# MoE expert pipeline: start of the expert sequence reordered on the tensor engine, with the alpha-times-x seed of the output banks split in two

A Trainium2 kernel in raw Bass, reviewed for correctness before it was run.

## The reference

~~~python
import math
import jax, jax.numpy as jnp
from jax import lax
import numpy as np
D_MODEL = 1024
BATCH = 1
SEQ = 256
DEPTH = 2
DN_ALPHA = (2 * DEPTH) ** 0.25
DN_BETA = (8 * DEPTH) ** -0.25
LN_EPS = 1e-5
CONV_WIDTH = D_MODEL // 2
CONV_GROUPS = 8
CONV_TAPS = 3
LRU_WIDTH = D_MODEL // 2
LRU_HEADS = 8
LRU_HEAD_DIM = LRU_WIDTH // LRU_HEADS
LRU_CONV_TAPS = 4
LRU_C = 8.0
L0_IN_COLS = 3 * CONV_WIDTH + 2 * LRU_WIDTH
N_HEADS = 16
HEAD_DIM = 64
N_KV_GROUPS = 4
HEADS_PER_GROUP = N_HEADS // N_KV_GROUPS
KV_WIDTH = N_KV_GROUPS * HEAD_DIM
CMP_STRIDE = 16
CMP_BLOCK = 2 * CMP_STRIDE
CMP_HIDDEN = 256
SEL_BLOCK = 64
N_SEL = 16
WINDOW = 512
Q_BLOCK = 128
ROPE_THETA = 10000.0
L1_IN_COLS = N_HEADS * HEAD_DIM + 6 * KV_WIDTH + 3 * N_HEADS
FORCE = 1e4
NEG = -1e30
TINY = 1e-30
N_GROUPS = 4
EXPERTS_PER_GROUP = 8
N_EXPERTS = N_GROUPS * EXPERTS_PER_GROUP
TOP_K = 2
EXPERT_FF = 512
MOE_BLOCK = 256
kernel_name = "hybrid_conv_rglru_nsa_hiermoe_deepnorm"
F32 = jnp.float32
def _layernorm(x, g, b):
    xf = x.astype(F32)
    mu = jnp.mean(xf, -1, keepdims=True)
    var = jnp.mean(jnp.square(xf - mu), -1, keepdims=True)
    y = (xf - mu) * lax.rsqrt(var + LN_EPS)
    return (y * g.astype(F32) + b.astype(F32)).astype(x.dtype)
def _causal_dwconv(x, w):
    taps, S = w.shape[0], x.shape[1]
    xp = jnp.pad(x, ((0, 0), (taps - 1, 0), (0, 0)))
    y = xp[:, 0:S] * w[0]
    for k in range(1, taps):
        y = y + xp[:, k:k + S] * w[k]
    return y
def _rglru(xc, w_a, b_a, w_x, b_x, lam):
    Bn, S, C = xc.shape
    xh = xc.reshape(Bn, S, LRU_HEADS, LRU_HEAD_DIM)
    r = jax.nn.sigmoid((jnp.einsum('bshi,hij->bshj', xh, w_a).reshape(Bn, S, C) + b_a).astype(F32))
    i = jax.nn.sigmoid((jnp.einsum('bshi,hij->bshj', xh, w_x).reshape(Bn, S, C) + b_x).astype(F32))
    log_a = -LRU_C * r * jax.nn.softplus(-lam.astype(F32))
    a = jnp.exp(log_a)
    mult = jnp.sqrt(jnp.maximum(-jnp.expm1(2.0 * log_a), 0.0))
    u = mult * i * xc.astype(F32)
    def comb(left, right):
        a1, b1 = left
        a2, b2 = right
        return a1 * a2, a2 * b1 + b2
    _, h = lax.associative_scan(comb, (a, u), axis=1)
    return h.astype(xc.dtype)
def _even_mixer(x, w_in, conv_w, lru_conv_w, lru_conv_b, w_a, b_a, w_x, b_x, lam, w_out):
    z = x @ w_in
    W = CONV_WIDTH
    bg, cg, hc, gate, xl = jnp.split(z, [W, 2 * W, 3 * W, 3 * W + LRU_WIDTH], axis=-1)
    y_conv = bg * _causal_dwconv(cg * hc, conv_w)
    xc = _causal_dwconv(xl, lru_conv_w) + lru_conv_b
    y_lru = _rglru(xc, w_a, b_a, w_x, b_x, lam) * jax.nn.gelu(gate)
    return jnp.concatenate([y_conv, y_lru], axis=-1) @ w_out
def _rope(x, cos, sin):
    xf = x.astype(F32)
    x1, x2 = jnp.split(xf, 2, axis=-1)
    c = cos[None, :, None, :]
    s = sin[None, :, None, :]
    return jnp.concatenate([x1 * c - x2 * s, x2 * c + x1 * s], axis=-1).astype(x.dtype)
def _masked_softmax(s, mask):
    s = jnp.where(mask, s, NEG)
    s = s - jnp.max(s, axis=-1, keepdims=True)
    p = jnp.exp(s) * mask
    return p / jnp.maximum(jnp.sum(p, axis=-1, keepdims=True), TINY)
def _compress(k, pe, w1, w2):
    Bn, S, G, dk = k.shape
    ch = k.reshape(Bn, S // CMP_STRIDE, CMP_STRIDE, G, dk)
    blocks = jnp.concatenate([ch[:, :-1], ch[:, 1:]], axis=2)
    blocks = blocks + pe[None, None, :, None, :]
    flat = blocks.transpose(0, 1, 3, 2, 4).reshape(Bn, blocks.shape[1], G, CMP_BLOCK * dk)
    return jax.nn.gelu(flat @ w1) @ w2
def _nsa_mixer(x, w_in, cmp_k_pe, cmp_k_w1, cmp_k_w2, cmp_v_pe, cmp_v_w1, cmp_v_w2, w_out):
    Bn, S, _ = x.shape
    G, R, dk = N_KV_GROUPS, HEADS_PER_GROUP, HEAD_DIM
    z = x @ w_in
    qd = N_HEADS * HEAD_DIM
    cuts = [qd + j * KV_WIDTH for j in range(7)]
    q, kc, vc, ks, vs, kw, vw, gl = jnp.split(z, cuts, axis=-1)
    q = q.reshape(Bn, S, N_HEADS, dk)
    kc, vc, ks, vs, kw, vw = [t.reshape(Bn, S, G, dk) for t in (kc, vc, ks, vs, kw, vw)]
    pos = jnp.arange(S, dtype=F32)
    inv = ROPE_THETA ** (-jnp.arange(0, dk, 2, dtype=F32) / dk)
    ang = pos[:, None] * inv[None, :]
    cos, sin = jnp.cos(ang), jnp.sin(ang)
    q = _rope(q, cos, sin)
    kc = _rope(kc, cos, sin)
    ks = _rope(ks, cos, sin)
    kw = _rope(kw, cos, sin)
    gates = jax.nn.sigmoid(gl.astype(F32)).reshape(Bn, S, G, R, 3)
    kcmp = _compress(kc, cmp_k_pe, cmp_k_w1, cmp_k_w2)
    vcmp = _compress(vc, cmp_v_pe, cmp_v_w1, cmp_v_w2)
    n_cmp = kcmp.shape[1]
    n_slc = S // SEL_BLOCK
    n_top = min(N_SEL, n_slc)
    ksb = ks.reshape(Bn, n_slc, SEL_BLOCK, G, dk).transpose(0, 3, 1, 2, 4)
    vsb = vs.reshape(Bn, n_slc, SEL_BLOCK, G, dk).transpose(0, 3, 1, 2, 4)
    kwp = jnp.pad(kw, ((0, 0), (WINDOW, 0), (0, 0), (0, 0)))
    vwp = jnp.pad(vw, ((0, 0), (WINDOW, 0), (0, 0), (0, 0)))
    c_start = jnp.arange(n_cmp) * CMP_STRIDE
    j_idx = jnp.arange(n_slc)
    j_start = j_idx * SEL_BLOCK
    overlap = ((c_start[:, None] < j_start[None, :] + SEL_BLOCK)
               & (c_start[:, None] + CMP_BLOCK > j_start[None, :])).astype(F32)
    scale = HEAD_DIM ** -0.5
    bidx = jnp.arange(Bn)[:, None, None, None]
    gidx = jnp.arange(G)[None, :, None, None]
    def block(qi):
        qs = qi * Q_BLOCK
        t = qs + jnp.arange(Q_BLOCK)
        qb = lax.dynamic_slice_in_dim(q, qs, Q_BLOCK, 1).reshape(Bn, Q_BLOCK, G, R, dk)
        gb = lax.dynamic_slice_in_dim(gates, qs, Q_BLOCK, 1)
        s_c = jnp.einsum('bqgrd,bcgd->bgrqc', qb, kcmp).astype(F32) * scale
        m_c = (c_start + CMP_BLOCK - 1)[None, :] <= t[:, None]
        p_c = _masked_softmax(s_c, m_c)
        o_c = jnp.einsum('bgrqc,bcgd->bqgrd', p_c.astype(x.dtype), vcmp)
        imp = jnp.einsum('bgrqc,cj->bgqj', p_c, overlap)
        bt = t // SEL_BLOCK
        forced = ((j_idx[None, :] == 0) | (j_idx[None, :] == bt[:, None])
                  | (j_idx[None, :] == bt[:, None] - 1))
        future = j_idx[None, :] > bt[:, None]
        imp = jnp.where(forced, FORCE, jnp.where(future, -FORCE, imp))
        _, sel = lax.top_k(imp, n_top)
        ksel = ksb[bidx, gidx, sel]
        vsel = vsb[bidx, gidx, sel]
        s_s = jnp.einsum('bqgrd,bgqnkd->bgrqnk', qb, ksel).astype(F32) * scale
        kpos = sel[..., None] * SEL_BLOCK + jnp.arange(SEL_BLOCK)
        m_s = (kpos <= t[None, None, :, None, None]).reshape(Bn, G, 1, Q_BLOCK, n_top * SEL_BLOCK)
        p_s = _masked_softmax(s_s.reshape(Bn, G, R, Q_BLOCK, n_top * SEL_BLOCK), m_s)
        p_s = p_s.reshape(Bn, G, R, Q_BLOCK, n_top, SEL_BLOCK).astype(x.dtype)
        o_s = jnp.einsum('bgrqnk,bgqnkd->bqgrd', p_s, vsel)
        kwb = lax.dynamic_slice_in_dim(kwp, qs, WINDOW + Q_BLOCK, 1)
        vwb = lax.dynamic_slice_in_dim(vwp, qs, WINDOW + Q_BLOCK, 1)
        wpos = qs - WINDOW + jnp.arange(WINDOW + Q_BLOCK)
        m_w = ((wpos[None, :] <= t[:, None]) & (wpos[None, :] > t[:, None] - WINDOW)
               & (wpos[None, :] >= 0))
        s_w = jnp.einsum('bqgrd,bkgd->bgrqk', qb, kwb).astype(F32) * scale
        p_w = _masked_softmax(s_w, m_w).astype(x.dtype)
        o_w = jnp.einsum('bgrqk,bkgd->bqgrd', p_w, vwb)
        o = gb[..., 0:1] * o_c + gb[..., 1:2] * o_s + gb[..., 2:3] * o_w
        return o.astype(x.dtype).reshape(Bn, Q_BLOCK, N_HEADS * dk)
    out = lax.map(block, jnp.arange(S // Q_BLOCK))
    out = out.transpose(1, 0, 2, 3).reshape(Bn, S, N_HEADS * dk)
    return out @ w_out
def _hier_moe(x, w_rg, b_rg, w_re, b_re, w_gate, w_up, w_down):
    Bn, S, D = x.shape
    T = Bn * S
    xf = x.reshape(T, D)
    tok_ar = jnp.arange(T)
    lg = (xf @ w_rg).astype(F32) + b_rg.astype(F32)
    pg = jax.nn.softmax(lg, axis=-1)
    g_star = jnp.argmax(lg, axis=-1)
    p_grp = pg[tok_ar, g_star][:, None]
    le = ((xf @ w_re).astype(F32) + b_re.astype(F32)).reshape(T, N_GROUPS, EXPERTS_PER_GROUP)
    pe = jax.nn.softmax(le[tok_ar, g_star], axis=-1)
    v, idx = lax.top_k(pe, TOP_K)
    w = p_grp * v / jnp.sum(v, axis=-1, keepdims=True)
    e = g_star[:, None] * EXPERTS_PER_GROUP + idx
    A = T * TOP_K
    e_flat = e.reshape(A)
    w_flat = w.reshape(A)
    tok = jnp.repeat(tok_ar, TOP_K)
    order = jnp.argsort(e_flat)
    e_s, tok_s, w_s = e_flat[order], tok[order], w_flat[order]
    counts = jnp.bincount(e_flat, length=N_EXPERTS)
    starts = jnp.cumsum(counts) - counts
    padded = (counts + MOE_BLOCK - 1) // MOE_BLOCK * MOE_BLOCK
    pad_end = jnp.cumsum(padded)
    pad_start = pad_end - padded
    dest = pad_start[e_s] + jnp.arange(A) - starts[e_s]
    n_blocks = -(-A // MOE_BLOCK) + N_EXPERTS
    P = n_blocks * MOE_BLOCK
    xs = jnp.zeros((P, D), x.dtype).at[dest].set(xf[tok_s])
    block_e = jnp.minimum(jnp.searchsorted(pad_end, jnp.arange(n_blocks) * MOE_BLOCK, side='right'),
                          N_EXPERTS - 1)
    def expert_block(args):
        xb, eb = args
        h = jax.nn.silu(xb @ w_gate[eb]) * (xb @ w_up[eb])
        return h @ w_down[eb]
    ys = lax.map(expert_block, (xs.reshape(n_blocks, MOE_BLOCK, D), block_e)).reshape(P, D)
    y = jnp.zeros((T, D), x.dtype).at[tok_s].add(ys[dest] * w_s[:, None].astype(x.dtype))
    return y.reshape(Bn, S, D)
def _moe_params(key, prefix):
    k = jax.random.split(key, 7)
    D = D_MODEL
    return {
        prefix + "router_group_w": jax.random.normal(k[0], (D, N_GROUPS), F32) * D ** -0.5,
        prefix + "router_group_b": jax.random.normal(k[1], (N_GROUPS,), F32) * 0.01,
        prefix + "router_expert_w": jax.random.normal(k[2], (D, N_EXPERTS), F32) * D ** -0.5,
        prefix + "router_expert_b": jax.random.normal(k[3], (N_EXPERTS,), F32) * 0.01,
        prefix + "expert_w_gate": jax.random.normal(k[4], (N_EXPERTS, D, EXPERT_FF), F32) * D ** -0.5,
        prefix + "expert_w_up": jax.random.normal(k[5], (N_EXPERTS, D, EXPERT_FF), F32) * D ** -0.5,
        prefix + "expert_w_down": jax.random.normal(k[6], (N_EXPERTS, EXPERT_FF, D), F32)
        * (EXPERT_FF ** -0.5 * DN_BETA),
    }
def _ln_params(key, prefix):
    k1, k2 = jax.random.split(key)
    return {prefix + "_g": 1.0 + 0.02 * jax.random.normal(k1, (D_MODEL,), F32),
            prefix + "_b": 0.02 * jax.random.normal(k2, (D_MODEL,), F32)}
def setup_inputs(seed: int = 0) -> dict:
    key = jax.random.key(seed)
    ks = jax.random.split(key, 32)
    D = D_MODEL
    p = {}
    p["x"] = jax.random.normal(ks[0], (BATCH, SEQ, D), F32)
    p["l0_w_in"] = jax.random.normal(ks[1], (D, L0_IN_COLS), F32) * D ** -0.5
    p["l0_conv_w"] = jax.random.normal(ks[2], (CONV_TAPS, CONV_WIDTH), F32) * CONV_TAPS ** -0.5
    p["l0_lru_conv_w"] = jax.random.normal(ks[3], (LRU_CONV_TAPS, LRU_WIDTH), F32) * LRU_CONV_TAPS ** -0.5
    p["l0_lru_conv_b"] = jax.random.normal(ks[4], (LRU_WIDTH,), F32) * 0.01
    p["l0_lru_w_a"] = jax.random.normal(ks[5], (LRU_HEADS, LRU_HEAD_DIM, LRU_HEAD_DIM), F32) * LRU_HEAD_DIM ** -0.5
    p["l0_lru_b_a"] = jax.random.normal(ks[6], (LRU_WIDTH,), F32) * 0.01
    p["l0_lru_w_x"] = jax.random.normal(ks[7], (LRU_HEADS, LRU_HEAD_DIM, LRU_HEAD_DIM), F32) * LRU_HEAD_DIM ** -0.5
    p["l0_lru_b_x"] = jax.random.normal(ks[8], (LRU_WIDTH,), F32) * 0.01
    u = jax.random.uniform(ks[9], (LRU_WIDTH,), F32, minval=0.9, maxval=0.999)
    a0 = u ** (1.0 / LRU_C)
    p["l0_lru_lambda"] = jnp.log(a0) - jnp.log1p(-a0)
    p["l0_w_out"] = jax.random.normal(ks[10], (CONV_WIDTH + LRU_WIDTH, D), F32) * (D ** -0.5 * DN_BETA)
    p.update(_ln_params(ks[11], "l0_ln1"))
    p.update(_moe_params(ks[12], "l0_"))
    p.update(_ln_params(ks[13], "l0_ln2"))
    ones_kv = jnp.ones((KV_WIDTH,), F32)
    beta_kv = jnp.full((KV_WIDTH,), DN_BETA, F32)
    col_scale = jnp.concatenate([jnp.ones((N_HEADS * HEAD_DIM,), F32), ones_kv, beta_kv, ones_kv, beta_kv,
                                 ones_kv, beta_kv, jnp.ones((3 * N_HEADS,), F32)])
    p["l1_w_in"] = jax.random.normal(ks[14], (D, L1_IN_COLS), F32) * (D ** -0.5) * col_scale[None, :]
    p["l1_cmp_k_pe"] = jax.random.normal(ks[15], (CMP_BLOCK, HEAD_DIM), F32) * 0.02
    p["l1_cmp_k_w1"] = jax.random.normal(ks[16], (CMP_BLOCK * HEAD_DIM, CMP_HIDDEN), F32) * (CMP_BLOCK * HEAD_DIM) ** -0.5
    p["l1_cmp_k_w2"] = jax.random.normal(ks[17], (CMP_HIDDEN, HEAD_DIM), F32) * CMP_HIDDEN ** -0.5
    p["l1_cmp_v_pe"] = jax.random.normal(ks[18], (CMP_BLOCK, HEAD_DIM), F32) * 0.02
    p["l1_cmp_v_w1"] = jax.random.normal(ks[19], (CMP_BLOCK * HEAD_DIM, CMP_HIDDEN), F32) * (CMP_BLOCK * HEAD_DIM) ** -0.5
    p["l1_cmp_v_w2"] = jax.random.normal(ks[20], (CMP_HIDDEN, HEAD_DIM), F32) * CMP_HIDDEN ** -0.5
    p["l1_w_out"] = jax.random.normal(ks[21], (N_HEADS * HEAD_DIM, D), F32) * (D ** -0.5 * DN_BETA)
    p.update(_ln_params(ks[22], "l1_ln1"))
    p.update(_moe_params(ks[23], "l1_"))
    p.update(_ln_params(ks[24], "l1_ln2"))
    return p
def reference(x,
              l0_w_in, l0_conv_w, l0_lru_conv_w, l0_lru_conv_b, l0_lru_w_a, l0_lru_b_a, l0_lru_w_x,
              l0_lru_b_x, l0_lru_lambda, l0_w_out, l0_ln1_g, l0_ln1_b,
              l0_router_group_w, l0_router_group_b, l0_router_expert_w, l0_router_expert_b,
              l0_expert_w_gate, l0_expert_w_up, l0_expert_w_down, l0_ln2_g, l0_ln2_b,
              l1_w_in, l1_cmp_k_pe, l1_cmp_k_w1, l1_cmp_k_w2, l1_cmp_v_pe, l1_cmp_v_w1, l1_cmp_v_w2,
              l1_w_out, l1_ln1_g, l1_ln1_b,
              l1_router_group_w, l1_router_group_b, l1_router_expert_w, l1_router_expert_b,
              l1_expert_w_gate, l1_expert_w_up, l1_expert_w_down, l1_ln2_g, l1_ln2_b):
    mixers = (
        lambda h: _even_mixer(h, l0_w_in, l0_conv_w, l0_lru_conv_w, l0_lru_conv_b, l0_lru_w_a, l0_lru_b_a,
                              l0_lru_w_x, l0_lru_b_x, l0_lru_lambda, l0_w_out),
        lambda h: _nsa_mixer(h, l1_w_in, l1_cmp_k_pe, l1_cmp_k_w1, l1_cmp_k_w2, l1_cmp_v_pe, l1_cmp_v_w1,
                             l1_cmp_v_w2, l1_w_out),
    )
    norms1 = ((l0_ln1_g, l0_ln1_b), (l1_ln1_g, l1_ln1_b))
    norms2 = ((l0_ln2_g, l0_ln2_b), (l1_ln2_g, l1_ln2_b))
    moes = ((l0_router_group_w, l0_router_group_b, l0_router_expert_w, l0_router_expert_b,
             l0_expert_w_gate, l0_expert_w_up, l0_expert_w_down),
            (l1_router_group_w, l1_router_group_b, l1_router_expert_w, l1_router_expert_b,
             l1_expert_w_gate, l1_expert_w_up, l1_expert_w_down))
    for layer in range(DEPTH):
        x = _layernorm(DN_ALPHA * x + mixers[layer](x), *norms1[layer])
        x = _layernorm(DN_ALPHA * x + _hier_moe(x, *moes[layer]), *norms2[layer])
    return x
_drawn_inputs = setup_inputs
def setup_inputs(seed=0):
    import zlib
    import numpy as np
    out = dict(_drawn_inputs(seed))
    spreads = {}
    factors = {'l0_lru_conv_b': 7.359,
     'l0_lru_b_a': 64.0,
     'l0_lru_b_x': 64.0,
     'l0_router_group_b': 8.0,
     'l0_router_expert_b': 25.598,
     'l1_cmp_k_pe': 31.119,
     'l1_cmp_k_w1': 5.682,
     'l1_cmp_k_w2': 4.39,
     'l1_cmp_v_pe': 23.327,
     'l1_router_group_b': 64.0,
     'l1_router_expert_b': 31.259,
     'l1_ln2_g': 8.158,
     'l1_ln2_b': 7.805,
     'l0_ln2_g': 2.708}
    for name, (base, spread) in spreads.items():
        noise = np.random.default_rng([zlib.crc32(name.encode()), seed]).standard_normal(out[name].shape)
        drawn = base * np.exp(spread * noise) if base else spread * noise
        out[name] = __import__('jax').numpy.asarray(drawn.astype(out[name].dtype))
    for name, factor in factors.items():
        out[name] = (out[name] * factor).astype(out[name].dtype)
    return out
~~~

## The kernel before

This version passed the check below.

Parts that the change does not touch are left out, as marked.

~~~python
import concourse.bass as bass
from concourse import mybir
from contextlib import ExitStack
SEQ, D, FF, NE, NG = 256, 1024, 512, 32, 4
CW = 512
KT = D // 128
NT = SEQ // 128
WIN = 64
NSLOT = 2 * SEQ
NPAD = NSLOT + WIN
NWIN = SEQ // WIN
ALPHA = (2 * 2) ** 0.25
LN_EPS = 1e-5
NH, DK, NKV = 16, 64, 4
NBLK = SEQ // 16 - 1
NB = NBLK + 1
SCALE = DK ** -0.5
TINY = 1e-30
RING = 9
GL = 48
L0_COLS = [4 * CW, 3 * CW, CW, 2 * CW, 0]
L0_UNITS = 7
L1_UNITS = 9
MIX_BASE = [0, L0_UNITS + 3 * NE]
EXP_BASE = [L0_UNITS, L0_UNITS + 3 * NE + L1_UNITS]
L1_COLS = [2, 3, 4, 0, 1]
C_ID, C_UP, C_ONE, C_CAUS, C_IOTA, C_EPS, C_ROW, C_ALPHA = 0, 128, 256, 384, 512, 1024, 1025, 1026
N_CONST = 1154
A_ROPE, A_CMPA, A_CMPM, A_OWN, N_ATT = 0, 128, 160, 192, 200
P_CONV, P_LCONV, P_LCB, P_BA, P_BX, P_LAM = 0, 12, 28, 32, 36, 40
N_PARAM = 44
def program(nc, a, out):
    f32, i32, u32 = mybir.dt.float32, mybir.dt.int32, mybir.dt.uint32
    ALU, ACT, AX = mybir.AluOpType, mybir.ActivationFunctionType, mybir.AxisListType
    ctx = ExitStack()
    with ctx:
        def sb(name, shape, dt=f32):
            return ctx.enter_context(nc.sbuf_tensor(name, shape, dt))
        def sem(name):
            return ctx.enter_context(nc.semaphore(name))
# ... lines 41 to 59 left out
        bank = [ctx.enter_context(nc.psum_tensor(f"bank{i}", [128, 512], f32)) for i in range(8)]
# ... lines 61 to 117 left out
        P = w_(2048, 1536).rearrange("p (n s) -> p n s", n=3)
# ... lines 119 to 121 left out
        GB = [2048, 9600]
        S = {n: sem(n) for n in (
# ... lines 124 to 126 left out
            "router_ps gneg_ready gexp_done eneg_ready eexp_done assign_ready pos_ps slot_ready pick_ready "
            "gather_ps gather_act gather_dve rows_ps rows_evac sel_zeroed offs_ready colid_ready xw_ready gu_done gu_evac turn_done "
            "silu_done h_ready down_done y_evac sel_ready sel_half eq_done sc_out dve_step act_step "
            "z1_done z1_evac z1_rope gl_done gT_ready gl_evac kdup_done ct_ps ct_evac blk_zeroed blk_ready cmp1_done cmp1_gelu hc_ps hc_evac cmp2_done "
            "kc_zeroed kc_evac vbd_ready kT_ps kpad_zeroed kpad_ready qT_ps qT_evac sc_cmp pc_sub pc_exp pc_ready pcT_ps pcT_evac "
# ... lines 132 to 136 left out
        UNITS = 24
# ... lines 138 to 142 left out
        GATHER = [0, 1, 7, 2, 3, 0, 1, 7]
        def resid(q, t, h):
            return bank[7 if (q, t, h) == (2, 0, 0) else 2 * t + h][:, :]
        BLOCK_END = [3, 7, 15, 23]
        PT = [ring[:, (MIX_BASE[1] + 5 + i) % RING, :] for i in range(2)]
# ... lines 148 to 168 left out
        def _(sp):
# ... lines 170 to 181 left out
            for L in range(2):
# ... lines 183 to 223 left out
                def expert_loads(e, r):
                    for k, src in enumerate(expert_srcs(L, e)):
                        used = ("gu_done", "gu_done", "down_done")[k]
                        sp.wait_ge(S[used], NE * L + e - 2)
                        load(EXP_BASE[L] + 3 * r + k, src)
                with sp.Fori(0, 9) as i:
                    for r in range(3):
                        e = sp.snap(i * 3 + 3 + r)
# ... lines 232 to 235 left out
                most = sp.value_load(mxi[0:1, 0:1], min_val=0, max_val=SEQ)
                with sp.If(most > WIN):
                    v = ovf[L]
                    sp.wait_ge(S["down_done"], NE * L + NE - 1)
# ... lines 240 to 246 left out
                    again(0)
                    with sp.Fori(1, NE) as e:
                        again(sp.snap(e + 0))
                    sp.wait_ge(v["down"], NE * (NWIN - 1))
# ... lines 251 to 255 left out
        def _(pool):
# ... lines 257 to 265 left out
            for L in range(2):
# ... lines 267 to 306 left out
                pool.wait_ge(S["gather_ps"], 10 * (L + 1))
                pool.wait_ge(S["gather_act"], 5 * (L + 1))
                pool.wait_ge(S["gather_dve"], 5 * (L + 1))
                pool.wait_ge(S["pads_zeroed"], 3 + L)
                pool.wait_ge(S["offs_ready"], L + 1)
# ... lines 312 to 314 left out
                window(1, S["xw_ready"])()
                with pool.Fori(2, NE) as e:
                    copy = window(e, S["xw_ready"])
                    pool.wait_ge(S["gu_done"], e + NE * L)
                    copy()
                pool.wait_ge(S["gu_done"], NE * (L + 1))
                most = pool.value_load(mxi[0:1, 0:1], min_val=0, max_val=SEQ)
                with pool.If(most > WIN):
                    with pool.Fori(0, NE) as e:
                        for w in range(1, NWIN):
                            window(e + NE * w, ovf[L]["xw"])()
                            pool.wait_ge(ovf[L]["gu"], e * (NWIN - 1) + w)
        @block.tensor
        def _(pe):
# ... lines 329 to 388 left out
            def mixer1():
# ... lines 390 to 464 left out
                def scores(n):
                    t, x, j, us = unit_of(n)
                    N = 512 // len(us)
# ... lines 468 to 547 left out
                        pe.wait_ge(S["o_evac"], 2)
                        m = n - (UNITS - 4)
                        project_out(1, oT, 0, 0, range(2 * m, 2 * m + 2))
                values(3)
                project_out(1, oT, 0, 1)
                pe.wait_ge(S["o_evac"], 4)
                project_out(1, oT, 1, 0)
                project_out(1, oT, 1, 1)
            def moe(L):
                for t in range(NT):
                    transpose_x(t, S["x_ready"], 4 * L + t + 1)
                    pe.wait_ge(S["router_loaded"], 16 * (L + 1))
                    pe.wait_ge(S["xT_evac"], 4 * (2 * L) + 2 * t + 2)
                    for k in range(KT):
                        last = mm(bank[0][:, 64 * t:64 * t + 36], moe_xT[:, k, 128 * t:128 * t + 128], wr[:, k, :],
                                  start=(k == 0), stop=(k == KT - 1))
                last.then_inc(S["router_ps"], 1)
                am = rt[:, 256:320].rearrange("p (t e) -> p t e", t=NT)
                pe.wait_ge(S["assign_ready"], L + 1)
                mm(bank[1][:, 0:64], upper, am.rearrange("p t e -> p (t e)"), start=True, stop=False)
                mm(bank[1][:, 32:64], ones, am[:, 0, :], start=False, stop=True)
                mm(bank[1][:, 64:96], ones, am[:, 0, :], start=True, stop=False)
                mm(bank[1][:, 64:96], ones, am[:, 1, :], start=False, stop=True).then_inc(S["pos_ps"], 1)
                pe.wait_ge(S["pick_ready"], 2 * L + 1)
                for c in range(KT):
                    for t in range(NT):
                        last = mm(bank[2 + c // 4][:, 128 * (c % 4):128 * (c % 4) + 128], x_tok[:, t, 128 * c:128 * c + 128],
                                  pick[:, t, 0:128], start=(t == 0), stop=(t == NT - 1))
                    if c % 4 == 3:
                        last.then_inc(S["gather_ps"], 1)
                def gather(c):
                    for t in range(NT):
                        last = mm(bank[GATHER[c]][:, 0:384], x_tok[:, t, 128 * c:128 * c + 128], pick[:, t, 128:512],
                                  start=(t == 0), stop=(t == NT - 1))
                    last.then_inc(S["gather_ps"], 1)
                pe.wait_ge(S["pick_ready"], 2 * L + 2)
                gather(0)
                gather(1)
                def gate_up(wg, wu, s, window=xw):
                    for k in range(KT):
                        mm(bank[4][0:64, :], window[:, k, :], wg[:, k, :], start=(k == 0), stop=(k == KT - 1))
                        last = mm(bank[4][64:128, :], window[:, k, :], wu[:, k, :], start=(k == 0), stop=(k == KT - 1))
                    last.then_inc(s, 1)
                def turn(s):
                    for c in range(4):
                        last = tr(bank[5][:, 128 * c:128 * c + 128], gu[:, 128 * c:128 * c + 128], ident)
                    last.then_inc(s, 1)
                def down(wd, hin, s):
                    for k in range(4):
                        mm(bank[6][0:64, :], hin[:, k, :], wd[:, k, 0:512], start=(k == 0), stop=(k == 3))
                        last = mm(bank[6][64:128, :], hin[:, k, :], wd[:, k, 512:1024], start=(k == 0), stop=(k == 3))
                    last.then_inc(s, 1)
                def scatter(s, end=False, extra=False):
                    for t in range(NT):
                        for h in range(2):
                            last = mm(bank[2 * t + h][:, :], sel[h][:, 128 * t:128 * t + 128], yw, start=False, stop=end,
                                      skip_group_check=extra)
                            if end:
                                last.then_inc(S["resid_ps"], 1)
                    if not end:
                        last.then_inc(s, 1)
                def arrive(n0, i, k):
                    pe.wait_ge(full[slot_of(n0)], i * 16 + arrived(n0))
                    return ring[:, slot_of(n0), :].rearrange("p (k c) -> p k c", k=k)
                def expert_in(e, r, i):
                    pe.wait_ge(S["xw_ready"], e + (NE - 1) * L)
                    wg, wu = [arrive(EXP_BASE[L] + 3 * r + k, i, KT) for k in range(2)]
                    gate_up(wg, wu, S["gu_done"])
                def expert_turn(e):
                    pe.wait_ge(S["gu_evac"], e + (NE * L + 1))
                    turn(S["turn_done"])
                def expert_down(e, r, i):
                    pe.wait_ge(S["h_ready"], e + (NE * L + 1))
                    down(arrive(EXP_BASE[L] + 3 * r + 2, i, 4), hT, S["down_done"])
                def expert_out(e, end=False):
                    pe.wait_ge(S["y_evac"], e + (NE * L + 1))
                    pe.wait_ge(S["sel_ready"], e + (NE * L + 1))
                    scatter(S["sc_out"], end)
                pe.wait_ge(S["gather_act"], 5 * L + 1)
                pe.wait_ge(S["gather_dve"], 5 * L + 1)
                gate_up(arrive(EXP_BASE[L], 0, KT), arrive(EXP_BASE[L] + 1, 0, KT), S["gu_done"], xsT[:, :, 0:WIN])
                gather(2)
                gather(3)
                expert_turn(0)
                gather(4)
                pe.wait_ge(S["gather_act"], 5 * L + 2)
                gather(5)
                expert_down(0, 0, 0)
                pe.wait_ge(S["gather_dve"], 5 * L + 2)
                gather(6)
                pe.wait_ge(S["gather_act"], 5 * L + 3)
                gather(7)
                pe.wait_ge(S["gather_dve"], 5 * L + 3)
                pe.wait_ge(S["gather_act"], 5 * L + 4)
                for n in range(2):
                    for c in range(2):
                        for t in range(NT):
                            last = mm(bank[2 + n][:, 256 * c + 128 * t:256 * c + 128 * t + 128],
                                      slotw[:, n, c, t:t + 1].to_broadcast([128, 128]), ident, start=True, stop=True)
                    last.then_inc(S["rows_ps"], 1)
                expert_in(1, 1, 0)
                pe.wait_ge(S["rows_evac"], 2 * (L + 1))
                pe.wait_ge(S["gather_act"], 5 * (L + 1))
                pe.wait_ge(S["gather_dve"], 5 * (L + 1))
                for t in range(NT):
                    for h in range(2):
                        mm(bank[2 * t + h][:, :], alpha, x_tok[:, t, 512 * h:512 * h + 512], start=True, stop=False)
                expert_turn(1)
                expert_out(0)
                expert_in(2, 2, 0)
                expert_down(1, 1, 0)
                expert_turn(2)
                expert_out(1)
                with pe.Fori(0, 9) as i:
                    for r in range(3, 6):
                        expert_in(i * 3 + r, r, i)
                        expert_down(i * 3 + (r - 1), r - 1, i)
                        expert_turn(i * 3 + r)
                        expert_out(i * 3 + (r - 1))
                expert_in(30, 30, 0)
                expert_down(29, 29, 0)
                expert_turn(30)
                expert_out(29)
                expert_down(30, 30, 0)
                expert_in(31, 31, 0)
                expert_turn(31)
                expert_out(30)
                pe.wait_ge(S["h_ready"], NE * (L + 1))
                most = pe.value_load(mxi[0:1, 0:1], min_val=0, max_val=SEQ)
                with pe.If(most > WIN):
                    v = ovf[L]
                    wg, wu = [ring[:, slot_of(EXP_BASE[L] + k), :].rearrange("p (k c) -> p k c", k=KT) for k in range(2)]
                    wd = ring[:, slot_of(EXP_BASE[L] + 2), :].rearrange("p (k c) -> p k c", k=4)
                    with pe.Fori(0, NE) as e:
                        for n in ("gate_in", "up_in", "down_in"):
                            pe.wait_ge(v[n], e * 16 + 16)
                        for w in range(1, NWIN):
                            c = e * (NWIN - 1) + w
                            pe.wait_ge(v["xw"], c)
                            gate_up(wg, wu, v["gu"])
                            pe.wait_ge(v["gu_evac"], c)
                            turn(v["turn"])
                            pe.wait_ge(v["h"], c)
                            down(wd, hT2, v["down"])
                            pe.wait_ge(v["y_evac"], c)
                            pe.wait_ge(v["sel"], 2 * c)
                            scatter(v["out"], extra=True)
                expert_down(31, 31, 0)
                expert_out(31, end=True)
            pe.wait_ge(S["ident_loaded"], 16)
            mixer0()
            pe.wait_ge(S["consts_loaded"], 16)
            moe(0)
            mixer1()
            moe(1)
        @block.scalar
        def _(act):
            fn = nc.scalar.activation
            act.dma_start(par[:, :], a["params"]).then_inc(S["params_loaded"], 16)
            def evac_T(dst, s_ps, base, s_done, banks=(4, 5, 6, 7)):
                for t in range(NT):
                    for hf in range(2):
                        act.wait_ge(s_ps, base + 2 * t + hf + 1)
                        fn(dst[:, 4 * hf:4 * hf + 4, 128 * t:128 * t + 128],
                           bank[banks[2 * t + hf]][:, :].rearrange("p (c t) -> p c t", c=4), ACT.Copy).then_inc(s_done, 1)
            def layernorm(q):
                act.wait_ge(S["consts_loaded"], 16)
                for t in range(NT):
                    act.wait_ge(S["var_ready"], 2 * q + t + 1)
                    fn(sd[:, t:t + 1], mv[:, t, 1:2], ACT.Sqrt, bias=eps).then_inc(S["sd_ready"], 1)
            def mixer0():
                for b in (0, 2):
                    act.wait_ge(S["x0T_ps"], b + 1)
                    fn(xT0[:, 0:4, 64 * b:64 * b + 128], bank[b][:, :].rearrange("p (c t) -> p c t", c=4), ACT.Copy).then_inc(S["x0T_act"], 1)
                act.wait_ge(S["softplus_e"], 1)
                fn(sp_t[:, 2, :], sp_t[:, 1, :], ACT.Exp, scale=-1.0).then_inc(S["act_step"], 1)
                act.wait_ge(S["pads_zeroed"], 1)
                for b in range(2):
                    act.wait_ge(S["z0_done"], b + 1)
                    for c in (2 * b, 2 * b + 1):
                        last = fn(xl[:, c, 3:259], bank[4 + c][:, 0:256], ACT.Copy)
                    last.then_inc(S["z0_act"], 1)
                for b in range(2):
                    act.wait_ge(S["z0_done"], 2 + b + 1)
                    fn(gate[:, 2 * b:2 * b + 2, :], bank[2 + b][:, :].rearrange("p (c t) -> p c t", c=2), ACT.Gelu_apprx_tanh).then_inc(S["z0_act"], 1)
                for g in range(8):
                    act.wait_ge(S["gate_ps"], g // 2 + 1)
                    dst = (rg if g < 4 else ig)[:, g % 4, :]
                    bias = par[:, (P_BA if g < 4 else P_BX) + g % 4:(P_BA if g < 4 else P_BX) + g % 4 + 1]
                    fn(dst, bank[4 + g // 2][:, 256 * (g % 2):256 * (g % 2) + 256], ACT.Sigmoid, bias=bias).then_inc(S["gate_sig"], 1)
                act.wait_ge(S["softplus_done"], 1)
                act.wait_ge(S["gate_sig"], 8)
                for c in range(4):
                    fn(th[:, c, :], rg[:, c, :], ACT.Tanh, scale=sp_t[:, 4, c:c + 1]).then_inc(S["lru_T"], 1)
                act.wait_ge(S["lru_T"], 4)
                for c in range(4):
                    fn(rg[:, c, :], rg[:, c, :], ACT.Exp, scale=sp_t[:, 5, c:c + 1]).then_inc(S["lru_exp"], 1)
                act.wait_ge(S["lru_m2"], 1)
                fn(th[:, :, :], th[:, :, :], ACT.Sqrt, scale=2.0).then_inc(S["lru_mult"], 1)
                act.wait_ge(S["pads_zeroed"], 2)
                for b in range(2):
                    act.wait_ge(S["z0_done"], 4 + b + 1)
                    fn(cghc[:, 2 * b:2 * b + 2, 2:258], bank[b][:, :].rearrange("p (c t) -> p c t", c=2), ACT.Copy).then_inc(S["z0_act"], 1)
            def mixer1():
                evac_T(xT1, S["xT_ps"], 4, S["xT_evac"])
                def chunk(c, t):
                    act.wait_ge(S["z1_done"], 2 * c + t + 1)
                    bk = bank[2 * (c % 2) + t]
                    if c >= 3:
                        fn(qz[:, t, c - 3].rearrange("p j u d -> p u j d"),
                           bk[:, :].rearrange("p (u j d) -> p u j d", u=2, j=4), ACT.Copy).then_inc(S["z1_evac"], 1)
# ... lines 759 to 792 left out
                chunk(3, 0)
                chunk(3, 1)
                chunk(4, 0)
                chunk(4, 1)
                for b in range(2):
                    act.wait_ge(S["kT_ps"], b + 1)
                    for u in range(2):
                        if b == 0:
                            act.wait_ge(S["z1_done"], 10)
                            act.wait_ge(S["kpad_zeroed"], 2)
                        fn(kpad[64 * u:64 * u + 64, :, u, b, :], bank[5 + b][64 * u:64 * u + 64, :].rearrange("p (a t) -> p a t", a=2),
                           ACT.Copy).then_inc(S["kpad_ready"], 1)
                def evac_q(t, x, b):
                    act.wait_ge(S["qT_ps"], 2 * x + t + 1)
                    fn(qT[:, t, x].rearrange("p j q -> p (j q)"), bank[b][:, :], ACT.Copy).then_inc(S["qT_evac"], 1)
                act.wait_ge(S["cmp1_done"], 1)
                act.wait_ge(S["gl_evac"], 4)
                fn(hc, bank[7][:, 0:256], ACT.Gelu_apprx_tanh).then_inc(S["cmp1_gelu"], 1)
                evac_q(0, 0, 2)
                evac_q(1, 0, 3)
                act.wait_ge(S["cmp2_done"], 1)
                act.wait_ge(S["kc_zeroed"], 1)
                for u in range(2):
                    fn(kcbd[64 * u:64 * u + 64, :, u, :], bank[5][64 * u:64 * u + 64, 0:64].rearrange("p (a u c) -> p a u c", a=2, u=2)[:, :, u, :],
                       ACT.Copy).then_inc(S["kc_evac"], 1)
                evac_q(0, 1, 4)
                evac_q(1, 1, 3)
                def exps(n):
                    k = 4 if n < 8 else 2
                    W = 512 // k
                    act.wait_ge(S["nm_ready"], n + 1)
                    if n == 0:
                        act.wait_ge(S["qT_ps"], 4)
                    if n >= 3:
                        act.wait_ge(S["pt_ps"], n - 2)
                    for i in range(k):
                        last = fn(P[:, n % 3, W * i:W * i + W], bank[n % 3][:, W * i:W * i + W], ACT.Exp, scale=SCALE,
                                  bias=asm[:, n % 3, 4 + i:5 + i], accum_out=asm[:, n % 3, 8 + i:9 + i])
                    last.then_inc(S["p_exp"], 1)
                def evac(n):
                    t, x, j, us = unit_of(n)
                    at = 512 * j if t == 0 else 512 * (2 * j + us[0])
                    act.wait_ge(S["pt_ps"], n + 1)
                    if t == 1:
                        act.wait_ge(S["pv_done"], x + 1)
                    fn(PT[x][:, at:at + 512], bank[3 + n % 2][:, :], ACT.Copy).then_inc(S["pt_evac"], 1)
                for n in range(3):
                    exps(n)
                for n in range(UNITS):
                    evac(n)
                    if n + 3 < UNITS:
                        exps(n + 3)
                    if n == 0:
                        act.wait_ge(S["pc_sub"], 1)
                        fn(pc, pc, ACT.Exp).then_inc(S["pc_exp"], 1)
                    if n == 3:
                        act.wait_ge(S["pcT_ps"], 1)
                        fn(pcT.rearrange("p t a q -> p (t a q)"), bank[7][:, :], ACT.Copy).then_inc(S["pcT_evac"], 1)
            def moe(L):
                evac_T(moe_xT, S["xT_ps"], 8 * L, S["xT_evac"])
                for t in range(NT):
                    act.wait_ge(S["gneg_ready"], L + 1)
                    fn(rt[:, 640 + 4 * t:644 + 4 * t], rt[:, 0:72].rearrange("p (t c) -> p t c", t=NT)[:, t, 0:4], ACT.Exp,
                       bias=rt[:, 120 + t:121 + t], accum_out=rt[:, 122 + t:123 + t]).then_inc(S["gexp_done"], 1)
                for t in range(NT):
                    act.wait_ge(S["eneg_ready"], L + 1)
                    fn(rt[:, 144 + 8 * t:152 + 8 * t], rt[:, 128 + 8 * t:136 + 8 * t], ACT.Exp,
                       bias=rt[:, 160 + t:161 + t], accum_out=rt[:, 162 + t:163 + t]).then_inc(S["eexp_done"], 1)
                for t in range(NT):
                    fn(rt[:, 208 + 2 * t:210 + 2 * t], rt[:, 168 + 8 * t:170 + 8 * t], ACT.Exp,
                       bias=rt[:, 160 + t:161 + t]).then_inc(S["eexp_done"], 1)
                act.wait_ge(S["gather_ps"], 10 * L + 1)
                fn(xsT[:, 0:4, 0:128], bank[2][:, :].rearrange("p (c s) -> p c s", c=4), ACT.Copy).then_inc(S["gather_act"], 1)
                def gathered(c):
                    act.wait_ge(S["gather_ps"], 10 * L + 3 + c)
                    fn(xsT[:, c, 128:NSLOT], bank[GATHER[c]][:, 0:384], ACT.Copy).then_inc(S["gather_act"], 1)
                gathered(0)
                act.wait_ge(S["gu_done"], NE * L + 1)
                fn(gu, bank[4][:, :], ACT.Copy).then_inc(S["gu_evac"], 1)
                gathered(2)
                def silu(hout, s):
                    fn(hout, bank[5][:, :].rearrange("p (k u s) -> p k u s", k=4, u=2)[:, :, 0, :], ACT.Silu).then_inc(s, 1)
                def gate_up_out(e):
                    act.wait_ge(S["gu_done"], e + (NE * L + 1))
                    fn(gu, bank[4][:, :], ACT.Copy).then_inc(S["gu_evac"], 1)
                def down_out(e):
                    act.wait_ge(S["down_done"], e + (NE * L + 1))
                    fn(yw, bank[6][:, :], ACT.Copy).then_inc(S["y_evac"], 1)
                def gated(e):
                    act.wait_ge(S["turn_done"], e + (NE * L + 1))
                    silu(hT, S["silu_done"])
                gated(0)
                gathered(4)
                gathered(6)
                for n in range(2):
                    act.wait_ge(S["rows_ps"], 2 * L + n + 1)
                    fn(rows[:, n].rearrange("p c t -> p (c t)"), bank[2 + n][:, :], ACT.Copy).then_inc(S["rows_evac"], 1)
                down_out(0)
                gate_up_out(1)
                gated(1)
                with act.Fori(2, NE - 1) as e:
                    gate_up_out(e)
                    down_out(e - 1)
                    gated(e)
                down_out(NE - 2)
                gate_up_out(NE - 1)
                gated(NE - 1)
                most = act.value_load(mxi[0:1, 0:1], min_val=0, max_val=SEQ)
                with act.If(most > WIN):
                    v = ovf[L]
                    with act.Fori(0, NE) as e:
                        for w in range(1, NWIN):
                            c = e * (NWIN - 1) + w
                            act.wait_ge(v["gu"], c)
                            fn(gu, bank[4][:, :], ACT.Copy).then_inc(v["gu_evac"], 1)
                            act.wait_ge(v["turn"], c)
                            silu(hT2, v["silu"])
                            act.wait_ge(v["down"], c)
                            fn(yw, bank[6][:, :], ACT.Copy).then_inc(v["y_evac"], 1)
                down_out(NE - 1)
            mixer0()
            layernorm(0)
            moe(0)
            layernorm(1)
            mixer1()
            layernorm(2)
            moe(1)
            layernorm(3)
        @block.vector
        def _(dve):
            v = nc.vector
            st = Steps(dve, S["dve_step"])
            step, settle = st.step, st.settle
            def layernorm(q):
                L, which = q // 2, q % 2
                g, b = gb_view(L, which)
                if q == 0:
                    dve.wait_ge(S["x_loaded"], 16)
                for t in range(NT):
                    xt = x_tok[:, t, :]
                    for h in range(2):
                        dve.wait_ge(S["resid_ps"], 4 * q + 2 * t + h + 1)
                        xs = x_tok[:, t, 512 * h:512 * h + 512]
                        if which == 0:
                            step(v.scalar_tensor_tensor(xs, xs, ALPHA, resid(q, t, h), ALU.mult, ALU.add))
                            settle()
                        else:
                            xs = bank[2 * t + h][:, :]
                        step(v.bn_stats(stats[:, t, h, :], xs))
                    settle()
                    v.bn_aggr(mv[:, t, :], stats[:, t, :, :].rearrange("p h s -> p (h s)")).then_inc(S["var_ready"], 1)
                    dve.wait_ge(S["var_ready"], 2 * q + t + 1)
                    dve.wait_ge(S[("gb1_loaded", "gb2_loaded")[which]], 32 * (L + 1))
                    for h in range(2):
                        xs = x_tok[:, t, 512 * h:512 * h + 512]
                        step(v.scalar_tensor_tensor(xs, bank[2 * t + h][:, :] if which else xs, mv[:, t, 0:1], g[:, 512 * h:512 * h + 512],
                                                    ALU.subtract, ALU.mult))
                    dve.wait_ge(S["sd_ready"], 2 * q + t + 1)
                    step(v.reciprocal(rstd[:, t:t + 1], sd[:, t:t + 1]))
                    settle()
                    v.scalar_tensor_tensor(xt, xt, rstd[:, t:t + 1], b, ALU.mult, ALU.add).then_inc(S["x_ready"], 1)
            def mixer0():
                for b in (1, 3):
                    dve.wait_ge(S["x0T_ps"], b + 1)
                    v.tensor_copy(xT0[:, 4:8, 64 * b - 64:64 * b + 64], bank[b][:, :].rearrange("p (c t) -> p c t", c=4)).then_inc(S["x0T_dve"], 1)
                dve.wait_ge(S["params_loaded"], 16)
                lam = par[:, P_LAM:P_LAM + 4]
                step(v.tensor_scalar(sp_t[:, 0, :], lam, -1.0, 0.0, ALU.mult, ALU.max))
                step(v.tensor_scalar(sp_t[:, 3, :], lam, -1.0, None, ALU.mult))
                settle()
                v.tensor_tensor(sp_t[:, 1, :], lam, sp_t[:, 3, :], ALU.max).then_inc(S["softplus_e"], 1)
                dve.wait_ge(S["act_step"], 1)
                y, s_, s2, p = sp_t[:, 2, :], sp_t[:, 1, :], sp_t[:, 3, :], sp_t[:, 4, :]
                step(v.tensor_scalar(p, y, 2.0, None, ALU.add))
                settle()
                step(v.reciprocal(s2, p))
                settle()
                step(v.tensor_tensor(s_, y, s2, ALU.mult))
                settle()
                step(v.tensor_tensor(s2, s_, s_, ALU.mult))
                settle()
                step(v.tensor_scalar(p, s2, 1.0 / 17, 1.0 / 15, ALU.mult, ALU.add))
                for c in (13, 11, 9, 7, 5, 3, 1):
                    settle()
                    step(v.tensor_tensor(p, p, s2, ALU.mult))
                    settle()
                    step(v.tensor_scalar(p, p, 1.0 / c, None, ALU.add))
                settle()
                step(v.tensor_tensor(p, p, s_, ALU.mult))
                settle()
                step(v.scalar_tensor_tensor(s2, p, 2.0, sp_t[:, 0, :], ALU.mult, ALU.add))
                settle()
                step(v.tensor_scalar(sp_t[:, 4, :], s2, 8.0, None, ALU.mult))
                v.tensor_scalar(sp_t[:, 5, :], s2, -8.0, None, ALU.mult).then_inc(S["softplus_done"], 1)
                settle()
                for c in range(4):
                    dve.wait_ge(S["z0_act"], c // 2 + 1)
                    step(v.tensor_scalar(xc[:, c, :], xl[:, c, 0:256], par[:, P_LCONV + 4 * c:P_LCONV + 4 * c + 1],
                                         par[:, P_LCB + c:P_LCB + c + 1], ALU.mult, ALU.add))
                for k in range(1, 4):
                    settle()
# ... lines 994 to 1163 left out
            def moe(L):
# ... lines 1165 to 1263 left out
                dve.wait_ge(S["gather_ps"], 10 * L + 2)
                v.tensor_copy(xsT[:, 4:8, 0:128], bank[3][:, :].rearrange("p (c s) -> p c s", c=4)).then_inc(S["gather_dve"], 1)
                for w in range(NWIN):
                    step(v.tensor_scalar(offw[:, w, :], offs, float(WIN * w), float(NSLOT), ALU.add, ALU.min))
# ... lines 1268 to 1274 left out
                for c in range(1, KT, 2):
# ... lines 1276 to 1278 left out
                    dve.wait_ge(S["gather_ps"], 10 * L + 3 + c)
                    v.tensor_copy(xsT[:, c, 128:NSLOT], bank[GATHER[c]][:, 0:384]).then_inc(S["gather_dve"], 1)
                used = rt[:, 320:448].rearrange("p (w e) -> p w e", w=NWIN)
                for w in range(NWIN):
# ... lines 1283 to 1288 left out
                settle()
                dve.wait_ge(S["rows_evac"], 2 * (L + 1))
                dve.wait_ge(S["sel_zeroed"], 2 * (L + 1))
                def select(w, e, s_eq, eq_done, s):
# ... lines 1293 to 1299 left out
                def expert(e, last=False):
                    dve.wait_ge(S["silu_done"], e + (NE * L + 1))
                    times_up(hT, S["h_ready"])
                    if not last:
                        dve.wait_ge(S["sc_out"], e + (NE - 1) * L)
                        select(0, e, S["eq_done"], e * 2 + (2 * NE * L + 2), (S["sel_half"], S["sel_ready"]))
                select(0, 0, S["eq_done"], 2 * NE * L + 2, (S["sel_half"], S["sel_ready"]))
                with dve.Fori(1, NE - 1) as e:
                    expert(e)
                expert(NE - 1, last=True)
                most = dve.value_load(mxi[0:1, 0:1], min_val=0, max_val=SEQ)
                with dve.If(most > WIN):
                    vo = ovf[L]
                    dve.wait_ge(S["sc_out"], (NE - 1) * (L + 1))
                    with dve.Fori(0, NE) as e:
                        for w in range(1, NWIN):
                            c = e * (NWIN - 1) + w
# ... lines 1317 to 1319 left out
                            dve.wait_ge(vo["out"], c)
                dve.wait_ge(S["sc_out"], (NE - 1) * (L + 1))
                select(0, NE - 1, S["eq_done"], 2 * NE * (L + 1), (S["sel_half"], S["sel_ready"]))
            mixer0()
# ... lines 1324 to 1331 left out
def constants():
    import numpy as np
    c = np.zeros((128, N_CONST), np.float32)
    i = np.arange(128)
# ... lines 1336 to 1344 left out
def attention_constants():
    import numpy as np
    c = np.zeros((128, N_ATT), np.float32)
    i = np.arange(128)
# ... lines 1349 to 1358 left out
def kernel(**inputs):
    import numpy as np
    import concourse.bacc as bacc
    from concourse.bass_utils import run_bass_kernel_spmd as run
    x = {k: np.ascontiguousarray(np.asarray(v)) for k, v in inputs.items()}
    def channels(v):
# ... lines 1365 to 1389 left out
    aps = {k: nc.dram_tensor("in_" + k, v.shape, mybir.dt.from_np(v.dtype), kind="ExternalInput").ap()
           for k, v in arrays.items()}
    out = nc.dram_tensor("out", (1, SEQ, D), mybir.dt.float32, kind="ExternalOutput").ap()
# ... lines 1393 to 1396 left out
~~~

## The change

The change fills the tensor engine's idle time around experts 0 to 2. The residual seed `alpha * x` is split by token tile. Banks 0 and 1 are seeded as soon as their last gathers are evacuated, and banks 2 and 3 once the slot rows have left them. The down projection of expert 1 and the gate/up of expert 2 move ahead of the scatter of expert 0. The scalar engine still evacuates expert 2's gate/up before expert 1's down output, and an explicit `sc_out` wait now protects `yw`.

~~~diff
--- before.py
+++ after.py
@@ -644,19 +644,21 @@
                         for t in range(NT):
                             last = mm(bank[2 + n][:, 256 * c + 128 * t:256 * c + 128 * t + 128],
                                       slotw[:, n, c, t:t + 1].to_broadcast([128, 128]), ident, start=True, stop=True)
                     last.then_inc(S["rows_ps"], 1)
-                expert_in(1, 1, 0)
-                pe.wait_ge(S["rows_evac"], 2 * (L + 1))
-                pe.wait_ge(S["gather_act"], 5 * (L + 1))
-                pe.wait_ge(S["gather_dve"], 5 * (L + 1))
-                for t in range(NT):
+                def alpha_x(t):
                     for h in range(2):
                         mm(bank[2 * t + h][:, :], alpha, x_tok[:, t, 512 * h:512 * h + 512], start=True, stop=False)
+                pe.wait_ge(S["gather_dve"], 5 * L + 4)
+                pe.wait_ge(S["gather_act"], 5 * (L + 1))
+                alpha_x(0)
+                expert_in(1, 1, 0)
                 expert_turn(1)
+                pe.wait_ge(S["rows_evac"], 2 * (L + 1))
+                alpha_x(1)
+                expert_down(1, 1, 0)
+                expert_in(2, 2, 0)
                 expert_out(0)
-                expert_in(2, 2, 0)
-                expert_down(1, 1, 0)
                 expert_turn(2)
                 expert_out(1)
                 with pe.Fori(0, 9) as i:
                     for r in range(3, 6):
@@ -889,9 +891,13 @@
                     fn(rows[:, n].rearrange("p c t -> p (c t)"), bank[2 + n][:, :], ACT.Copy).then_inc(S["rows_evac"], 1)
                 down_out(0)
                 gate_up_out(1)
                 gated(1)
-                with act.Fori(2, NE - 1) as e:
+                gate_up_out(2)
+                act.wait_ge(S["sc_out"], (NE - 1) * L + 1)
+                down_out(1)
+                gated(2)
+                with act.Fori(3, NE - 1) as e:
                     gate_up_out(e)
                     down_out(e - 1)
                     gated(e)
                 down_out(NE - 2)
~~~

## The check

The check is the build for the chip, then a run in the instruction-level simulator with its race detector on. The run must end, and the outputs must be finite and agree with the reference within bounds. The ways it can end:

A. it passes
B. a data race: two accesses to the same memory (SBUF, PSUM or DRAM) that nothing orders, a PSUM bank conflict among them
C. a semaphore race: a wait that different increments can meet, or an increment or clear that is not ordered with a wait and can change what the wait sees
D. deadlock or hang: instructions wait on each other for ever, whether the build finds the cycle, the simulator stops, or the run times out
E. NaN or inf turns up in an output or on the way
F. wrong values: finite, but they differ from the reference by more than the check allows
G. a read of memory that was never written or still holds another tile's data, or an access out of bounds
H. the build refuses the kernel: no space, an operand or instruction that the hardware rules do not allow, or a check of the builder such as low-precision accumulation
I. the chip stops the program with an error

## The review, before the run

**`yw` (riskiest).** ACT writes it in `down_out`, and PE reads it in `scatter`.
- Before, `down_done` for expert 1 came after `expert_out(0)` on PE, so it also proved that `scatter(0)` had read `yw`. Now `expert_down(1, 1, 0)` comes first and that proof is gone.
- The replacement is `act.wait_ge(S["sc_out"], (NE - 1) * L + 1)`. Each layer raises `sc_out` 31 times, because expert 31 raises `resid_ps` instead and the overflow path raises `v["out"]`. The target is therefore 1 in layer 0 and 32 in layer 1, which is exactly `scatter(0)`.
- From expert 2 on, `expert_down(2)` follows `expert_out(1)`, so the old proof holds again.

**Bank 6.** `down(1)` no longer follows PE's `y_evac` wait for expert 0.
- `expert_turn(1)` waits for `gu_evac >= NE*L+2`, which ACT raises in `gate_up_out(1)`, after `down_out(0)` in its own order.
- `h_ready >= NE*L+2` also passes through `gated(1)`, which is later still on ACT.
- The passing version already relies on a later ACT increment covering earlier ACT work, as in `exps`, where only `last` increments. Safe.

**Banks 0 and 1.** The last gathers there are `GATHER[5]=0` (DVE) and `GATHER[6]=1` (ACT).
- DVE increments are 5L+1 for the first copy, then +2, +3, +4, +5 for c = 1, 3, 5, 7. The wait for 5L+4 is c = 5.
- ACT increments for c = 0, 2, 4, 6 end at 5L+5. The wait for 5(L+1) is c = 6.
- Both targets match the bank owners.

**Banks 2 and 3.** Their gathers (c = 3, 4) are waited for before the row transposes. `alpha_x(1)` waits for `rows_evac >= 2*(L+1)`, and it precedes `expert_out(0)`, so every scatter lands on a seeded bank.

**Bank 7.** PE's explicit wait for `gather_dve` 5(L+1) is removed. Pool still waits for that value before `window(1, ...)`, and `expert_in(1)` waits for `xw_ready`, so the ordering remains transitive. PE does not write bank 7 again in this phase.

**Banks 4 and 5, `gu`, `hT`.**
- `gate_up(2)` overwrites bank 4 after `expert_turn(1)` waited for `gu_evac`.
- `gate_up_out(2)` overwrites `gu` after `gu_done` 3, which follows `turn(1)` on PE.
- `turn(2)` overwrites bank 5 after `expert_down(1)` waited for `h_ready` 2, so silu and times_up of expert 1 are done.
- `gated(2)` writes `hT` after `turn_done` 3, which follows `down(1)`.

**`sel`, `xw`, weight ring.**
- DVE still waits for `sc_out >= e + (NE-1)L` before the `select` of each expert from 1 on (overflow path apart).
- Pool refills `xw` for expert e after `gu_done >= e + NE*L`.
- The earlier `gu_done` and `down_done` increments still come from the matmuls that read the slot, so reloads cannot overtake reads.

**Deadlock.** With layer 0 numbers:
- PE's `gather_act` 5 needs ACT's `gathered(6)`, which needs only issued gathers and `turn_done` 1.
- `turn(1)` needs `gate_up_out(1)`; `down(1)` needs DVE's times_up after `select(0,0)`, which needs `rows_evac`. `gate_up(2)` needs `xw_ready` 2, released by `gu_done` 2.
- `scatter(0)` needs `y_evac` 1 and `sel_ready` 1, both already reachable.
- ACT's `gate_up_out(2)` needs `gu_done` 3, issued before `scatter(0)`. Its `sc_out` wait then clears, `down_out(1)` raises `y_evac` 2, and `scatter(1)` proceeds.
- `turn(2)` needs only `gu_evac` 3, raised before that `sc_out` wait. No cycle.

**Trip counts.** ACT peels e = 2 and loops 3 to 30; the tail covers `down_out(30)` and expert 31. Each expert still gets one gate/up evacuation, one down evacuation and one silu.

**Build and numerics.** No new operand shapes or buffers appear. Each output bank has one open accumulation group, and its order (seed, then experts 0, 1, ...) is unchanged. `x_tok` is only read, and `alpha` is covered by `consts_loaded`.

Least trust: bank 6 between `down_out(0)` and `down(1)`, which is now ordered only through other semaphores.

Chances: A 93%, B 3%, C 1%, D 1%, E 0.3%, F 1%, G 0.3%, H 0.3%, I 0.1%.
Forecast: A

## The result

The version passed the check.

## An earlier try

An earlier version of this change failed with a data race:

~~~text
PsumBankConflict: PSUM bank conflict (core 0): PE WRITE(bank1) and the earlier Activation READ(bank1) both use PSUM bank 1, partitions 0-31, and nothing orders them: the earlier instruction is Activation instruction #48 and engine PE is only synchronized with Activation instructions through #47. Two engines may not access one 2048-byte PSUM bank within the same 32-partition quadrant at the same time, reads included and whether or not their bytes overlap (here partitions 0-127 on Activation and 0-127 on PE): the bank is one single-ported RAM per partition and the hardware does not arbitrate. On trn2 the NEFF runs to completion and NRT reports TRAINIUM_NC_ERROR_TYPE_PSUM_COLLISION (NRT_EXEC_COMPLETED_WITH_ERR, code 1004), a colliding read can return corrupted data and a colliding Activation or DVE write is mostly dropped; measured for every pairing of a PE write, an Activation read or write and a DVE read or write in one block, clean across quadrants and across banks. Order the two with a semaphore wait, or put them on different banks. (neuron-cc's scheduler fences such pairs, in a pass concourse does not run; Tile serializes the accesses to each PSUM bank.)
[cut]
~~~

From that version to this one:

~~~diff
--- before.py
+++ after.py
@@ -643,18 +643,19 @@
                     for c in range(2):
                         for t in range(NT):
                             last = mm(bank[2 + n][:, 256 * c + 128 * t:256 * c + 128 * t + 128],
                                       slotw[:, n, c, t:t + 1].to_broadcast([128, 128]), ident, start=True, stop=True)
                     last.then_inc(S["rows_ps"], 1)
                 def alpha_x(t):
                     for h in range(2):
                         mm(bank[2 * t + h][:, :], alpha, x_tok[:, t, 512 * h:512 * h + 512], start=True, stop=False)
                 pe.wait_ge(S["gather_dve"], 5 * L + 4)
+                pe.wait_ge(S["gather_act"], 5 * (L + 1))
                 alpha_x(0)
                 expert_in(1, 1, 0)
                 expert_turn(1)
                 pe.wait_ge(S["rows_evac"], 2 * (L + 1))
                 alpha_x(1)
                 expert_down(1, 1, 0)
                 expert_in(2, 2, 0)
                 expert_out(0)
                 expert_turn(2)
~~~

## Which parts matter

Each of these was run through the same check:

- the change without its part at lines 648 to 658 (from `expert_in(1, 1, 0)`) of the kernel before: passed the check
- the change without its part at lines 893 to 893 (from `with act.Fori(2, NE - 1) as e:`) of the kernel before: failed with a data race ("RaceCondition: Single-core race (core 0) / WRITE(work) without proper synchronization with prior op READ(work) which is PE instruction #372, but this WRITE is only synchronized with PE instructions through #368. / Prior Instruction I-1128 :  PE Matmult out=[dt.float32@bank3_set:[[512, 128], [1, 512]]] in=[dt.float32@work_set+7424:[[12560, 128], [1, 512]], dt.float32@work_set+7296:[[12560, 128], [1, 128]]] start_tensor_calc=False stop_tensor_calc=False tile_size=(128, 128) tile_position=(0, 0)  update:S[sc_out]++1")

## Why

Two of the orderings that the reorder touches account for the recorded failures. The one on `yw` came free from the tensor engine's old program order and now needs an explicit wait. The one on banks 0 and 1 already had explicit waits ahead of all four seeds, and waits must stand ahead of the early seed too. A run tests the `yw` wait, and the earlier try tests the bank 1 wait.

**`yw`, scalar write against the scatter read.**
- `down_out(1)` overwrites `yw`, which `scatter(0)` reads.
- In the kernel before, `expert_out(0)` came ahead of both `expert_in(2, 2, 0)` and `expert_down(1, 1, 0)`. A scalar wait on either `gu_done` or `down_done` therefore also proved that `scatter(0)` had finished.
- Both now come ahead of `expert_out(0)`, so neither proves it. `act.wait_ge(S["sc_out"], (NE - 1) * L + 1)` takes over. Each layer raises `sc_out` 31 times, because expert 31 raises `resid_ps` instead, so the targets are 1 and 32.
- Without the scalar part the check reports a race on `work` against a PE read that carries `S[sc_out]++`. The write was synchronized through #368 and the read is #372. A scatter is four matmuls, so they are #369 to #372, and #368 fits the last matmul of `gate_up(2)`, directly ahead of them in code. That is the `gu_done` that `gate_up_out(2)` waits for. The message as printed does not name the writing instruction; `down_out(1)` is inferred.
- The wait is needed only once per layer. From expert 2 on, `expert_down(e)` follows `expert_out(e - 1)`, so the `down_done` that `down_out(e)` waits for again proves that `yw` is free.
- With the new scalar code and the old tensor order the check passes, as expected: the extra wait is then redundant.

**Banks 0 and 1, the early seed.**
- `alpha_x(0)` writes both banks. By `GATHER`, bank 0 was last used for c = 5, which the vector engine reads as its fourth `gather_dve` increment. Bank 1 was last used for c = 6, which the scalar engine reads as its fifth `gather_act` increment.
- The earlier try had only `pe.wait_ge(S["gather_dve"], 5 * L + 4)`. The latest scalar wait ahead of it was `5 * L + 4`, which covers `gathered(4)` on bank 3. The next scalar instruction is `gathered(6)` on bank 1.
- The tool says the same: PE write and Activation read on bank 1, synchronized through #47, conflict with #48.
- The kernel before waited for `gather_act` 5(L+1) ahead of all four seeds. Its `rows_evac` wait covered the point too, since those copies follow `gathered(6)`. In the new order `rows_evac` is awaited only after `alpha_x(0)`. Adding `pe.wait_ge(S["gather_act"], 5 * (L + 1))` is the whole step from the earlier try to the passing version.

**Banks 2 and 3.** `alpha_x(1)` comes after the wait for `rows_evac` 2(L+1) and ahead of `expert_out(0)`. Every scatter uses `start=False`. On a chip, a scatter moved ahead of the seed would have its sum overwritten by the seed's `start=True` (not run).

**Bank 6.** `down(1)` no longer follows PE's wait for `y_evac` of expert 0. `expert_turn(1)` waits for the second `gu_evac` of the layer, raised by `gate_up_out(1)`, which follows `down_out(0)` in scalar order. The race messages count how far one engine is synchronized with another, which fits this argument, and the version passes.

**Not settled.** Nothing shows whether the overflow branch under `most > WIN` was taken. No run without only the vector wait or only the `rows_evac` wait is shown, and no timing is shown.

## On a chip

Bank 6 is ordered only by a later scalar increment covering the earlier scalar read; the skill pages "TensorE: Matmul & The Clock Gate" and "PSUM — Partial Sum Buffer" give ScalarE a strict FIFO queue, but no run on a chip is shown. By the PSUM page, a bank overlap that slipped through would not stall the chip: the run would complete, normally with status 1004, and possibly with wrong data; near the edge of an overlap, reads came back wrong even without the error. Whether the reorder saves time on a chip is shown by nothing here.

## The review in hindsight

The forecast was right. The deciding step was on `yw`: the review saw that `down_done` for expert 1 "also proved that `scatter(0)` had read `yw`", that "that proof is gone", and then computed the replacement's targets, 1 and 32, from 31 increments per layer. The run without the scalar part confirms that this wait is what prevents a race.

The bank 0 and 1 step also did real work. It matched c = 5 to the vector engine and c = 6 to the scalar engine and checked both targets. The earlier try failed precisely for want of the second wait.

Two small flaws remain. The review called `yw` riskiest but then gave bank 6 the least trust; both recorded failures lie at `yw` and bank 1, and bank 6 held by the argument it gave. On `yw` it named only `down_done` as the lost proof. `gu_done` for expert 2 was lost as well, because `expert_in(2, 2, 0)` also moved ahead of `expert_out(0)`, and that is the increment the #368 in the race message fits.

## What to carry to other kernels

When work on one engine is moved ahead of other work, list every semaphore whose wait elsewhere silently proved that the overtaken work was done, and supply an explicit wait wherever no other chain of waits still proves it. When an early write covers several PSUM banks, find the last reader of each bank and its engine separately: a wait on one engine's count covers the other engine's read only if something orders that read before the counted increment, and a count one too low leaves the last reader open.
